# A change to a kernel

A Trainium2 kernel in raw Bass. Each change is traced through the code before it is run; then its result is given, and at the end why.

## The inputs

From the reference program:

~~~python
D_MODEL = 2048
BATCH = 1
SEQ = 512
DEPTH = 1
DEC_BATCH = 8
DEC_SEQ = 4
PAST_LEN = 2048
PAGE_SIZE = 128
A_HEADS = 16
A_HEAD_DIM = 64
A_WIDTH = A_HEADS * A_HEAD_DIM
DECAY_RANK = 64
ICLR_RANK = 64
A_COLS = 4 * A_WIDTH + DECAY_RANK + ICLR_RANK
GN_EPS = 64e-5
B_HEADS = 16
B_KV_HEADS = 4
B_GROUP = B_HEADS // B_KV_HEADS
B_HEAD_DIM = 64
B_WIDTH = B_HEADS * B_HEAD_DIM
B_KV_WIDTH = B_KV_HEADS * B_HEAD_DIM
B_COLS = 2 * B_WIDTH + 6 * B_KV_WIDTH + 3 * B_HEADS
CMP_BLOCK = 32
CMP_STRIDE = 16
SEL_BLOCK = 64
N_SELECT = 16
N_LOCAL = 2
WINDOW = 512
Q_BLOCK = 128
SEL_Q_BLOCK = 16
FORCED_SCORE = 1e4
ATTN_SCALE = B_HEAD_DIM ** -0.5
IN_COLS = A_COLS + B_COLS + 2 * D_MODEL
RMS_EPS = 1e-6
NEG = -1e30
kernel_name = 'hybrid_rwkv7_nsa_step'
~~~

The reference program's inputs, by name, type and shape:

~~~text
x_prompt: float32 [1, 512, 2048]
x_sample: float32 [8, 4, 2048]
cache_cmp_kv: float32 [1, 160, 128, 2, 4, 64]
cache_sel_kv: float32 [1, 160, 128, 2, 4, 64]
cache_win_kv: float32 [1, 8, 512, 2, 4, 64]
state_rwkv: float32 [1, 8, 16, 64, 64]
state_shift: float32 [1, 8, 4224]
page_table: int32 [8, 16]
norm_in: float32 [1, 2048]
w_in: float32 [1, 2048, 11952]
mu_shift: float32 [1, 4224]
w0: float32 [1, 1024]
w_up: float32 [1, 64, 1024]
a0: float32 [1, 1024]
a_up: float32 [1, 64, 1024]
k_k: float32 [1, 1024]
k_a: float32 [1, 1024]
r_k: float32 [1, 16, 64]
gn_w: float32 [1, 1024]
gn_b: float32 [1, 1024]
cmp_pos_k: float32 [1, 32, 64]
cmp_pos_v: float32 [1, 32, 64]
w_cmp_k: float32 [1, 64, 64]
w_cmp_v: float32 [1, 64, 64]
w_pa: float32 [1, 1024, 2048]
w_pb: float32 [1, 1024, 2048]
w_o: float32 [1, 2048, 2048]
norm_out: float32 [2048]
~~~

## The kernel

This version passes the check below. Parts that the changes do not touch are left out, as marked.

~~~python
from contextlib import ExitStack
import numpy as np
import concourse.bass as bass
from concourse import mybir
F32 = mybir.dt.float32
F32R = mybir.dt.float32r
I32 = mybir.dt.int32
ALU = mybir.AluOpType
ACT = mybir.ActivationFunctionType
AX = mybir.AxisListType
P = 128
D_MODEL = 2048
KD = D_MODEL // P
SEQ, DEC_B, DEC_T = 512, 8, 4
NS = DEC_B * DEC_T
NT = SEQ + NS
HALF = NT // 2
# ... lines 18 to 21 left out
HD = 64
KVW = 512
COL_Q, COL_GB, COL_C, COL_S, COL_W = 4224, 5248, 6272, 6784, 7296
COL_GATE = 7808
N_GATE = 48
ROW_M = COL_GATE + P
N_ROWS = ROW_M + 2 * D_MODEL
# ... lines 29 to 32 left out
N_SEL, SEL_BLOCK = 33, 64
G_KV = 4
# ... lines 35 to 41 left out
    def restart():
        eng.sem_clear(sem)
        count[0] = 0
    link.restart = restart
# ... lines 46 to 49 left out
FRONT_CHUNKS, KEY_CHUNKS, PROMPT_CHUNKS = 45, 70, 82
# ... lines 51 to 65 left out
N_RAW, N_SPLIT = 2, 3
class Shared:
    def __init__(self, nc, A, ctx):
        sb = lambda name, shape, dt=F32: ctx.enter_context(nc.sbuf_tensor(name, shape, dt))
# ... lines 70 to 74 left out
        self.ident = sb("ident", [P, P])
        acc = [ctx.enter_context(nc.psum_tensor(f"acc{i}", [P, 2, 512], F32)) for i in range(2)]
# ... lines 77 to 87 left out
        sem = nc.alloc_semaphore
        self.nc, self.A, self.T, self.acc = nc, A, T, acc
        self.w_in = [sem(f"w_in{j}") for j in range(N_RAW)]
        self.w_hi, self.w_lo, self.half_done, self.evac_done = (
            sem(n) for n in ("w_hi", "w_lo", "half_done", "evac_done"))
# ... lines 93 to 119 left out
        hi, lo, acc = T.Wh[h % N_SPLIT], T.Wl[h % N_SPLIT], self.acc[s % 2]
# ... lines 121 to 129 left out
    def evacuate(self, act, s, dst, scale=1.0):
# ... lines 131 to 133 left out
CH = 64
# ... lines 135 to 137 left out
STRIDE = 16
# ... lines 139 to 197 left out
def rwkv(nc, A, T, block):
    place, done_at, out_at, held, bank_of = job_tables()
    with ExitStack() as ctx:
        sb = lambda name, shape: ctx.enter_context(nc.sbuf_tensor(name, shape, F32))
        sem = nc.alloc_semaphore
        bank = ctx.enter_context(nc.psum_tensor("rbank", [P, 4, 512], F32))
        W, acc = T.W.stage(0, FRONT_CHUNKS), T.W.acc
        ident, xh, xl = T.ident, T.xh, T.xl
        epsg, eps = sb("epsg", [P, 1]), sb("eps", [P, 1])
        with ExitStack() as early:
            own = lambda name, shape: early.enter_context(nc.sbuf_tensor(name, shape, F32))
# ... lines 209 to 215 left out
        G = sb("G", [P, 2, NCH, P])
# ... lines 217 to 231 left out
        S, Sd, S_nat = [sb(f"S{j}", [P, P]) for j in range(2)], sb("Sd", [P, P]), sb("S_nat", [P, P])
# ... lines 233 to 240 left out
        x_in, g_ld, ones_set, eps_ready = sem("x_in"), sem("g_ld"), sem("ones_set"), sem("eps_ready")
        squared, ssum, rs_ready, xT_ready = sem("squared"), sem("ssum"), sem("rs_ready"), sem("xT_ready")
        xh_ready, xl_ready = sem("xh_ready"), sem("xl_ready")
        W.x_ready = xl_ready
        consts, wup_in = sem("r_consts"), [sem(f"r_wup{j}") for j in range(2)]
# ... lines 246 to 252 left out
        gated, turned_ready, derived, first_u = (sem("r_" + n) for n in ("gated", "turned_ready", "derived", "first_u"))
# ... lines 254 to 390 left out
                def one(f):
                    dve.wait_ge(scaled, 1 + 4 * p + f + 1)
                    last = mix(in4[:, f, :], u4[:, f, :], par[:, p, MU + f:MU + f + 1], shift[:, p, f, :])
                    last.then_inc(mixed, 1)
# ... lines 395 to 930 left out
def rest(nc, A, T, block):
# ... lines 932 to 934 left out
    CMP = [s for s in KV if ORDER[s] < 53]
    with ExitStack() as ctx:
        sb = lambda name, shape: ctx.enter_context(nc.sbuf_tensor(name, shape, F32))
        ps = lambda name, shape: ctx.enter_context(nc.psum_tensor(name, shape, F32))
        sem = nc.alloc_semaphore
        tpf = [ps(f"b_tpf{i}", [P, 4, P]) for i in range(2)]
        tps, ps_c = ps("b_tps", [P, 512]), ps("b_ps_c", [P, 4, P])
# ... lines 942 to 955 left out
        table_in, rows_in, consts = sem("b_table"), [sem(f"b_rows{j}") for j in range(2)], sem("b_consts")
        x_used, chain, pooled_ready, proj_mm, kv_ready, kv_sent = (
# ... lines 958 to 998 left out
        def _(pool):
            enter(pool)
            for s in KV:
                f = s - FIRST
                pool.wait_ge(full_ev, f + 1)
                src = u_tok[f % 2]
                pool.dma_start(A["u_tok"][:, :, (f + 1) * P:(f + 2) * P], src[:, :, :]).then_inc(tok_out[f % 2], 16)
                if f < 12:
                    dst = A[("p_cmp", "p_sel", "p_win")[f // 4]].rearrange("(t p) c -> p t c", p=P)
# ... lines 1008 to 1019 left out
        def _(act):
            f = nc.scalar.activation
            def evacuate(s):
                c, n = ORDER[s], store_at[s]
                if s in CMP:
                    dst = cpX[:, CMP.index(s), :]
                else:
# ... lines 1027 to 1032 left out
                    dst = ub[n % 4][:, :]
# ... lines 1034 to 1080 left out
        def _(dve):
# ... lines 1082 to 1121 left out
            def prompt_step(k, s):
# ... lines 1123 to 1125 left out
                src = cpX[:, 2 * k:2 * k + 2, 0:SEQ].rearrange("p g (n s) -> p g n s", s=STRIDE)[:, :, :, s]
# ... lines 1127 to 1142 left out
        def _(pe):
            mm = nc.tensor.matmul
            def transposes(s):
# ... lines 1146 to 1153 left out
                src = cpX[:, CMP.index(s), :] if s in CMP else ub[store_at[s] % 4][:, :]
# ... lines 1155 to 1158 left out
            def product(b):
                n = place_of[b]
                if n:
                    pe.wait_ge(kv_ready, n)
                else:
                    pe.wait_ge(consts, 64)
                if b == DEC_B:
                    N = SEQ // STRIDE
                    pe.wait_ge(prompt_ready, 2)
                    for kp in range(2):
                        mm(ps_c[:, kp, 0:N], wbd[:, 0, :], pooled_p[:, kp, :], start=True, stop=True)
                    for kp in range(2, 4):
                        ins = mm(ps_c[0:N, kp, :], pooled_p[:, kp, :], wbd[:, 1, :], start=True, stop=True)
                else:
                    pe.wait_ge(pooled_ready, b + 1)
                    x, k, v = pooled[b % 2], slice(0, HD), slice(HD, P)
                    for g2, rows in enumerate((k, v)):
                        mm(ps_c[rows, 0:2, :], w_kv[k, :], x[k, g2:G_KV:2, :], start=True, stop=True)
                    for g in range(G_KV):
                        ins = mm(ps_c[:, 2 + g // 2, g % 2 * HD:(g % 2 + 1) * HD], x[v, g, :], w_kv[v, :],
                                 start=True, stop=True)
                ins.then_inc(proj_mm, 1)
# ... lines 1181 to 1190 left out
def rwkv_samples(nc, A, ctx):
    sb = lambda name, shape: ctx.enter_context(nc.sbuf_tensor(name, shape, F32))
    sem = nc.alloc_semaphore
    X = sb("sx", [P, DEC_T, 6, HD])
    tab = sb("stab", [P, 5, HD])
    S, prod = (sb(n, [P, HD, HD]) for n in ("sS", "s_prod"))
    w, kraw, sq, kk, b, k2, rk, o, gate = (
# ... lines 1198 to 1201 left out
    loaded, chain, act_done, ready = sem("s_loaded"), sem("s_chain"), sem("s_act_done"), sem("s_ready_in")
# ... lines 1203 to 1263 left out
    def dve_steps(dve):
        link = same_engine(dve, low_chain)
# ... lines 1266 to 1269 left out
        def product(t):
            if t == 0:
                dve.wait_ge(state_in, 16)
            link(vv.tensor_tensor(low(prod), low(S), across(kk, t), ALU.mult))
# ... lines 1274 to 1297 left out
        link = same_engine(dve, chain)
# ... lines 1299 to 1306 left out
        link(stt(out=k2[:, :, :], in0=k2[:, :, :], scalar=1.0, in1=k, op0=ALU.add, op1=ALU.mult))
# ... lines 1308 to 1319 left out
        link = same_engine(dve, chain)
# ... lines 1321 to 1334 left out
N_TILE = SEQ // P
REP = 4
# ... lines 1337 to 1368 left out
def attend_prompt(nc, A, T, block):
    place, done_at, out_at, bank_of, held = prompt_jobs()
    with ExitStack() as ctx:
        sb = lambda name, shape: ctx.enter_context(nc.sbuf_tensor(name, shape, F32))
        sem = nc.alloc_semaphore
# ... lines 1374 to 1381 left out
        gates = sb("a_gates", [P, N_TILE, N_GATE])
        S, PT = ([sb(f"a_{n}{j}", [P, 2, SEQ]) for j in range(2)] for n in ("S", "PT"))
# ... lines 1384 to 1389 left out
        gates_in, gates_ready, zeroed = sem("a_gates_in"), sem("a_gates_ready"), sem("a_zeroed")
# ... lines 1391 to 1394 left out
        chain, sent, stored = sem("a_chain"), sem("a_sent"), [sem(f"a_stored{j}") for j in range(2)]
# ... lines 1396 to 1401 left out
        def taken(eng, *jobs):
# ... lines 1403 to 1406 left out
        def load_row(eng, w):
            g, r = ROWS[w]
            j = w % 2
            row = COL_Q + w * HD
# ... lines 1411 to 1486 left out
        def _(act):
            f = nc.scalar.activation
            highs, evacs = [W.h0 + 2], [W.s0]
            def evacuate(s):
# ... lines 1491 to 1496 left out
                act.dma_start(A["uT"][c * P:c * P + P, :], T.ub[n % 2][:, :]).then_inc(stored[n % 2], 16)
# ... lines 1498 to 1533 left out
            act.dma_start(gates[:, :, :], A["u_tok"][:, :, c:c + N_GATE]).then_inc(gates_in, 16)
# ... lines 1535 to 1540 left out
            act.wait_ge(gates_in, 16)
            f(gates[:, :, :], gates[:, :, :], ACT.Sigmoid).then_inc(gates_ready, 1)
# ... lines 1543 to 1547 left out
            for u in range(NU):
# ... lines 1549 to 1555 left out
                f(PT[u % 2][:, 0, 0:keys(t)], bank[:, bank_of["T0", u], 0:keys(t)], ACT.Copy).then_inc(ev_act, 1)
# ... lines 1557 to 1572 left out
        def _(dve):
            v = nc.vector
            link = same_engine(dve, chain)
            def maxes(u):
                w, t = divmod(u, N_TILE)
                for k in range(2):
                    job = (f"S{k}", u)
                    dve.wait_ge(pe_jobs, done_at[job])
                    v.tensor_tensor_reduce(
                        out=S[u % 2][:, k, 0:keys(t)], in0=bank[:, bank_of[job], 0:keys(t)],
                        in1=bias[w % 2][:, SEQ - keys(t):SEQ], scale=-1.0, scalar=3e38,
                        op0=ALU.add, op1=ALU.min, accum_out=mx[:, u % 4, k:k + 1]).then_inc(ev_dve, 1)
# ... lines 1585 to 1595 left out
            def outs(u):
# ... lines 1597 to 1607 left out
                v.scalar_tensor_tensor(out=out[g % 2][:, t, r, :], in0=o(2), scalar=coef[:, u % 4, 1:2],
                                       in1=part[u % 2][:, :], op0=ALU.mult, op1=ALU.add).then_inc(ev_dve, 1)
# ... lines 1610 to 1638 left out
        def _(pe):
            mm = nc.tensor.matmul
# ... lines 1641 to 1671 left out
            def turn(u):
# ... lines 1673 to 1710 left out
S_WIN, S_SEL, S_WNEW, S_SNEW, S_CMP, S_END = 0, 512, 2560, 2564, 2568, 2696
N_SELECT = 16
N_BP, N_UNIT, N_RING = DEC_B // 2, 5, 6
# ... lines 1714 to 1745 left out
def attend_samples(nc, A, T, block):
    order, place, done_at, out_at, bank_of, held = sample_jobs()
    W = T.W.stage(PROMPT_CHUNKS, N_CHUNK)
    with ExitStack() as ctx:
        sb = lambda name, shape: ctx.enter_context(nc.sbuf_tensor(name, shape, F32))
        sem = nc.alloc_semaphore
# ... lines 1752 to 1757 left out
        bias, S = sb("d_bias", [P, S_END]), sb("d_S", [P, S_WNEW])
# ... lines 1759 to 1762 left out
        lower, gmask = sb("d_lower", [P, N_SEL, N_SEL]), sb("d_gmask", [P, 2])
# ... lines 1764 to 1768 left out
        gates, tok_gates, own_head = sb("d_gates", [P, N_BP, 3]), sb("d_tok_gates", [NS, N_GATE]), sb("d_own_head", [P, 16])
        spread = PT[0][0:NS, 0:N_BP, :]
        row_gates = above[:, 0:12, 0:16]
        acc, o = sb("d_acc", [P, 2, HD]), [sb(f"d_o{j}", [P, HD]) for j in range(2)]
        table_in, bias_in, consts, q_in = sem("d_table_in"), sem("d_bias_in"), sem("d_consts"), sem("d_q_in")
# ... lines 1774 to 1780 left out
        o_ready, sent, chain = sem("d_o_ready"), sem("d_sent"), sem("d_chain")
# ... lines 1782 to 1784 left out
        def taken(eng, *jobs):
# ... lines 1786 to 1789 left out
        KEYS, VALUES = ("W", "K0", "K1", "K2", "K3"), ("PW", "P0", "P1", "P2", "P3")
        UNITS = [(name, bp) for bp in range(N_BP) for name in KEYS + VALUES]
        unit_of = {job: t for t, job in enumerate(UNITS)}
        arrivals = lambda t: 16 * sum(1 if m % N_UNIT == 0 else 4 for m in range(t % N_RING, t + 1, N_RING))
        def load_unit(eng, t, b2):
            bp, n, is_value = t // (2 * N_UNIT), t % N_UNIT, t // N_UNIT % 2
            b, dst = 2 * bp + b2, ring[t % N_RING][:, b2, :, :]
            if n == 0 and is_value:
                eng.dma_start(dst, A["win_v"][b]).then_inc(landed[b2][t % N_RING], 16)
# ... lines 1799 to 1828 left out
        def _(pool):
# ... lines 1830 to 1836 left out
            for dst, src in ((overlap, "overlap"), (gsum, "gsum"), (selc, "selc"), (lower, "lower"), (gmask, "gmask")):
                pool.dma_start(dst[:], A[src]).then_inc(consts, 16)
# ... lines 1839 to 1851 left out
        def _(act):
            f = nc.scalar.activation
            loads, highs, evacs = [W.h0 + 4], [W.h0 + 2], [W.s0]
            def evacuate(s):
# ... lines 1856 to 1861 left out
                act.dma_start(A["uT"][c * P:c * P + P, :], T.ub[n % 2][:, :]).then_inc(stored[n % 2], 16)
# ... lines 1863 to 1878 left out
            def out(job, dst, src):
                background(place[job])
                act.wait_ge(pe_jobs, done_at[job])
                f(dst, src, ACT.Copy).then_inc(ev_act, 1)
# ... lines 1883 to 1895 left out
            def store(bp):
                act.wait_ge(o_ready, bp + 1)
                act.dma_start(A["obS"][bp], o[bp % 2][:, :]).then_inc(sent, 16)
            background(4)
            enter(act)
            for g2 in range(2):
                for gp in range(2):
                    row = COL_Q + (2 * gp + g2) * REP * HD
                    act.dma_start(q_raw[g2 * HD:(g2 + 1) * HD, gp, :, :],
                                  A["uT"][row:row + REP * HD, SEQ:NT].rearrange("(r d) n -> d r n", r=REP)).then_inc(q_in, 16)
            for k, col in enumerate((COL_W, COL_S)):
                act.dma_start(kN[:, k, :, :], A["uT"][col:col + 2 * P, SEQ:NT].rearrange("(g p) n -> p g n", g=2)).then_inc(q_in, 16)
            act.dma_start(tok_gates[:, :], A["u_tail"][1:1 + NS, COL_GATE:COL_GATE + N_GATE]).then_inc(q_in, 16)
# ... lines 1909 to 1913 left out
            for g2 in range(2):
                rows = slice(g2 * HD, (g2 + 1) * HD)
# ... lines 1916 to 1919 left out
            f(tok_gates[:, :], tok_gates[:, :], ACT.Sigmoid).then_inc(gates_ready, 1)
# ... lines 1921 to 1957 left out
        def _(dve):
# ... lines 1959 to 1972 left out
            def small(bp):
# ... lines 1974 to 1976 left out
                tt(Sn[bp % 2][:, 1, :], b[:, P + DEC_T:P + 2 * DEC_T], bias[:, S_SNEW:S_CMP], ALU.add).then_inc(ev_dve, 1)
# ... lines 1978 to 2003 left out
            dve.sem_inc(gates_set, 1)
            dve.wait_ge(bias_in, 16)
            dve.wait_ge(consts, 16 * N_CONSTS)
# ... lines 2007 to 2009 left out
            for bp in range(N_BP):
# ... lines 2011 to 2013 left out
                for n in range(4):
                    a = S_SEL + 512 * n
                    tt(S[:, a:a + 512], got((f"K{n}", bp)), bias[:, a:a + 512], ALU.add).then_inc(ev_dve, 1)
# ... lines 2017 to 2021 left out
                tiles = S[:, S_SEL:S_WNEW].rearrange("p (j k) -> p j k", k=SEL_BLOCK)
# ... lines 2023 to 2052 left out
        def _(pe):
            mm = nc.tensor.matmul
# ... lines 2055 to 2059 left out
            rows = lambda b2, gp: slice(b2 * HD + gp * 32, b2 * HD + gp * 32 + 32)
# ... lines 2061 to 2084 left out
            def turn(b, bp, n):
# ... lines 2086 to 2123 left out
            for bp in range(N_BP):
                ins = mm(bank[:, BANK_A, bp * N_GATE:(bp + 1) * N_GATE], spread[:, bp, :], tok_gates[:, :], start=True, stop=True)
            ins.then_inc(gates_spread, 1)
            pe.wait_ge(consts, 16 * N_CONSTS)
            pe.wait_ge(q_ready, 1)
            pe.wait_ge(gates_set, 1)
            for job in order:
                name, bp = job
                background(place[job])
                if held[job] is not None:
                    taken(pe, held[job])
# ... lines 2135 to 2137 left out
                elif name == "ptc":
                    pe.wait_ge(c_norm, bp + 1)
                    ins = nc.tensor.transpose(b[:, 256:256 + P], Sc[:, :], T.ident[:, :])
                elif name == "imp":
                    taken(pe, ("ptc", bp))
                    ins = mm(b[:, 384:384 + N_SEL], PTc[bp % 2][:, :], overlap[:, :], start=True, stop=True)
                elif name == "imp2":
                    taken(pe, ("imp", bp))
                    ins = mm(b[:, 448:448 + N_SEL], gsum[:, :], imp[:, :], start=True, stop=True)
                elif name in KEYS:
                    ins = scores(b, bp, unit_of[job])
                elif name in ("TW", "T0", "T1", "T2", "T3"):
                    ins = turn(b, bp, ("TW", "T0", "T1", "T2", "T3").index(name))
                elif name == "Tn":
                    pe.wait_ge(n_exp, bp + 1)
                    for k in range(2):
                        ins = nc.tensor.transpose(b[0:DEC_T, k * P:(k + 1) * P], Sn[bp % 2][:, k, :], T.ident[:, :])
                elif name == "Pn":
                    ins = last_values(b, bp)
                else:
                    ins = values(b, bp, VALUES.index(name))
                ins.then_inc(pe_jobs, 1)
            background(SAMPLE_PIECES)
# ... lines 2161 to 2174 stand in the diff
        ident, ones, g_out, eps = sb("m_ident", [P, P]), sb("m_ones", [P, P]), sb("m_g_out", [P, KD]), sb("m_eps", [P, 1])
        own = lambda stack, name, shape, dt: stack.enter_context(nc.sbuf_tensor(name, shape, dt))
        with ExitStack() as place:
            o_hi = own(place, "m_o_hi", [P, KD, NT], F32R)
            with ExitStack() as upper:
                buf = own(upper, "m_buf", [P, KD * NT], F32)
                o_raw = own(upper, "m_o_raw", [P, KD, NT], F32)
                gT = buf[:, 0:KW * NT].rearrange("p (k n) -> p k n", n=NT)
                ob_tok = buf[:, KW * NT:KW * NT + 4096].rearrange("p (t n) -> p t n", t=4)
# ... lines 2184 to 2239 stand in the diff
                pool.dma_start(A["yT"][:, 4 * q:4 * q + 4, :], h[:, 4 * q:4 * q + 4, :]).then_inc(sent, 16)
            pool.wait_ge(sent, 64)
# ... lines 2242 to 2356 stand in the diff
                                       op0=ALU.mult, op1=ALU.mult).then_inc(scaled, 1)
# ... lines 2358 to 2419 stand in the diff
        T = Shared(nc, A, front)
        with nc.Block(no_gpsimd_drain=True) as block:
            for stage in (rwkv, rest, attend_prompt, attend_samples):
                stage(nc, A, T, block)
        nc.clear_and_free_semaphores(nc.allocated_since(before))
        nc.all_engine_barrier()
    merge_and_out(nc, A)
def laid_out(i):
    w = i["w_in"][0].reshape(KD, P, -1).transpose(1, 0, 2)
    w = np.concatenate([w[:, :, :COL_GATE + N_GATE], np.zeros((P, KD, P - N_GATE), np.float32),
                        w[:, :, COL_GATE + N_GATE:]], axis=2)
    w_all = w.reshape(P, 2, KH, N_CHUNK, P).transpose(3, 1, 0, 2, 4)[ORDER].reshape(2 * N_CHUNK, P, KH, P)
    x = np.concatenate([i["x_prompt"].reshape(SEQ, D_MODEL), i["x_sample"].reshape(NS, D_MODEL)])
    per_channel = lambda v: v.reshape(-1, P).T
    out = {
        "x": x,
        "xT": x.T.reshape(KD, P, NT).transpose(1, 0, 2),
        "g_in": per_channel(i["norm_in"][0]),
        "w_all": w_all,
        "par": np.concatenate([i["mu_shift"][0][:4 * A_WIDTH].reshape(4, 8, P).transpose(1, 2, 0)]
# ... lines 2440 to 2443 left out
        "shift": i["state_shift"][0][:, :4 * A_WIDTH].reshape(DEC_B, 4, 8, P).transpose(3, 2, 1, 0),
        "lora_shift": i["state_shift"][0][:, 4 * A_WIDTH:].T,
        "stab": np.stack([np.repeat(i[n][0].reshape(16, HD), DEC_B, axis=0)
                          for n in ("k_k", "k_a", "r_k", "gn_w", "gn_b")], axis=1),
        "state": i["state_rwkv"][0].transpose(1, 0, 2, 3).reshape(P, HD, HD),
        "cmp_rows": i["cache_cmp_kv"][0].reshape(N_POOL, 8, STRIDE, 2, G_KV, HD).transpose(0, 3, 5, 2, 4, 1)
# ... lines 2450 to 2470 left out
def constants():
# ... lines 2472 to 2474 left out
    two = lambda m: np.concatenate([m, m])
# ... lines 2476 to 2490 left out
    row = np.arange(P)
# ... lines 2492 to 2543 left out
    A = {}
    for name, a in arrays.items():
        arrays[name] = a = np.ascontiguousarray(a)
        A[name] = nc.dram_tensor(f"in_{name}", a.shape, mybir.dt.from_np(a.dtype), kind="ExternalInput").ap()
    for name, shape in _OUTS:
        A[name] = nc.dram_tensor(f"out_{name}", shape, F32, kind="ExternalOutput").ap()
    for name, shape in _SCRATCH:
        A[name] = nc.dram_tensor(f"tmp_{name}", shape, F32, kind="Internal").ap()
# ... lines 2552 to 2558 left out
~~~

## The check

Each version is built for the chip and then run in the instruction-level simulator with its race detector on. The run must end, and the outputs must be finite and agree with the reference within bounds. A version can fail by a data race, a semaphore race, a deadlock, NaN or inf, wrong values, a read of memory that it has not written, or a refusal by the build. The simulator fills memory that was never written with NaN and refuses most reads of bytes that still belong to an earlier tile.

## Change 1, to the kernel above

~~~diff
--- before.py
+++ after.py
@@ -2161,14 +2161,15 @@
         T.n_ended, T.pe_end = 4, (W.half_done, W.h1)
 KW = A_WIDTH // P
 N_OUT = D_MODEL // P
+N_HALVES, N_RING_M = 4 * N_OUT, 4
 def merge_and_out(nc, A):
     with ExitStack() as ctx:
         sb = lambda name, shape, dt=F32: ctx.enter_context(nc.sbuf_tensor(name, shape, dt))
         sem = nc.alloc_semaphore
         o_lo = sb("m_o_lo", [P, KD, NT], F32R)
-        w = [sb(f"m_w{j}", [P, KD, P]) for j in range(2)]
-        w_hi, w_lo = ([sb(f"m_w_{n}{j}", [P, KD, P], F32R) for j in range(2)] for n in ("hi", "lo"))
-        gates = [sb(f"m_gates{j}", [P, 2, NT]) for j in range(2)]
+        w = [sb(f"m_w{j}", [P, KW, P]) for j in range(N_RING_M)]
+        w_hi, w_lo = ([sb(f"m_w_{n}{j}", [P, KW, P], F32R) for j in range(N_RING_M)] for n in ("hi", "lo"))
+        gates = [sb(f"m_gates{j}", [P, NT]) for j in range(N_RING_M)]
         prod = sb("m_prod", [P, 2, NT])
         xr, sq = (sb("m_" + n, [P, 2, NT]) for n in ("xr", "sq"))
         oa_s, ob_s = (t[0:NS, :, :].rearrange("p a n -> p (a n)")[:, 0:1024] for t in (xr, sq))
@@ -2184,56 +2185,88 @@
                 sg = o_raw[:, KW:KD, :]
             m_hi, m_lo = (own(place, "m_m_" + n, [P, KD, NT], F32R) for n in ("hi", "lo"))
         h = own(ctx, "m_h", [P, KD, NT], F32)
-        ps = [[ctx.enter_context(nc.psum_tensor(f"m_ps{j}{k}", [P, 2, 512], F32)) for k in range(2)] for j in range(2)]
-        sum_sq = ps[0][1]
-        g_in, ob_in, oa_in, consts = sem("m_g_in"), sem("m_ob_in"), sem("m_oa_in"), sem("m_consts")
+        acc = [ctx.enter_context(nc.psum_tensor(f"m_acc{j}", [P, 2, 512], F32)) for j in range(2)]
+        turn = [ctx.enter_context(nc.psum_tensor(f"m_turn{j}", [P, 512], F32)) for j in range(2)]
+        sum_sq = ctx.enter_context(nc.psum_tensor("m_sum_sq", [P, 2, 512], F32))
+        oa_in, ob_in, g_in = ([sem(f"m_{n}{q}") for q in range(2)] for n in ("oa_in", "ob_in", "g_in"))
+        oa_s_in, ob_s_in, ident_in, g_out_in = (sem("m_" + n) for n in ("oa_s_in", "ob_s_in", "ident_in", "g_out_in"))
+        w_in, gates_in = ([sem(f"m_{n}{j}") for j in range(N_RING_M)] for n in ("w_in", "gates_in"))
+        x_in = [sem(f"m_x_in{j}") for j in range(2)]
+        w_hi_done, w_lo_done, half_done, gated = (sem("m_" + n) for n in ("w_hi_done", "w_lo_done", "half_done", "gated"))
         sig, silu, tps, taken, o_hi_done, o_lo_done = (
             sem("m_" + n) for n in ("sig", "silu", "tps", "taken", "o_hi_done", "o_lo_done"))
-        w_in, gates_in, x_in = ([sem(f"m_{n}{j}") for j in range(2)] for n in ("w_in", "gates_in", "x_in"))
-        w_hi_done, w_lo_done, mm_done, multiplied, m_sum, m_hi_done, m_lo_done = (
-            sem("m_" + n) for n in ("w_hi_done", "w_lo_done", "mm_done", "multiplied", "m_sum", "m_hi_done", "m_lo_done"))
+        multiplied, m_sum, m_hi_done, m_lo_done = (sem("m_" + n) for n in ("multiplied", "m_sum", "m_hi_done", "m_lo_done"))
         added, squared, summed, rooted, scaled, sent = (
             sem("m_" + n) for n in ("added", "squared", "summed", "rooted", "scaled", "sent"))
-        chain, settled, ones_set, gated = sem("m_chain"), sem("m_settled"), sem("m_ones_set"), sem("m_gated")
+        chain, ones_set = sem("m_chain"), sem("m_ones_set")
         block = ctx.enter_context(nc.Block(no_gpsimd_drain=True))
         two = lambda t: t.rearrange("p (a n) -> p a n", a=2)
+        UNITS = 3 * N_OUT
+        first_half = lambda n: n if n < 2 * N_OUT else 2 * n - 2 * N_OUT
+        last_half = lambda n: first_half(n + 1) - 1
+        AHEAD = 2
+        TURN_AT = 3
+        def halves_of(n):
+            first = 0 if n == 0 else first_half(n) + AHEAD
+            return range(first, min(first_half(n + 1) + AHEAD, N_HALVES))
+        def turns_of(n):
+            return (2 * (n - TURN_AT), 2 * (n - TURN_AT) + 1) if 0 <= n - TURN_AT < 4 else ()
         @block.sync
         def _(sp):
-            def weights(c, j):
-                src = A["w_mo"][bass.ds(c, 1)].rearrange("a p k n -> (a p) k n")
-                sp.dma_start(w[j][:, :, :], src).then_inc(w_in[j], 16)
-            def merge_gates(c, j):
-                src = A["uT"][ROW_M:N_ROWS, :].rearrange("(k c p) n -> c p k n", k=2, p=P)[bass.ds(c, 1)]
-                sp.dma_start(gates[j][:, :, :], src.rearrange("a p k n -> (a p) k n")).then_inc(gates_in[j], 16)
-            def residual(n, j):
-                sp.dma_start(xr[:, j, :], A["xT"][:, bass.ds(n, 1), :].rearrange("p a n -> p (a n)"))\
-                    .then_inc(x_in[j], 16)
-            sp.dma_start(ob_tok, A["obN"]).then_inc(ob_in, 16)
-            sp.dma_start(o_raw[:, 0:KW, 0:SEQ], A["oaT"].rearrange("c p n -> p c n")).then_inc(oa_in, 16)
-            for c in range(2):
-                weights(c, c)
-                merge_gates(c, c)
-            with sp.Fori(1, 8) as i:
-                for j in range(2):
-                    c = i * 2 + j
-                    sp.wait_ge(w_lo_done, c - 1)
-                    weights(c, j)
-                    sp.wait_ge(multiplied, c + 1)
-                    merge_gates(c, j)
-            for c in (N_OUT, N_OUT + 1):
-                sp.wait_ge(w_lo_done, c - 1)
-                weights(c, c % 2)
+            def weights(x):
+                if x < 2 * N_OUT:
+                    src = A["w_mo"][x % N_OUT][:, x // N_OUT * KW:(x // N_OUT + 1) * KW, :]
+                else:
+                    c, k = divmod(x - 2 * N_OUT, 2)
+                    src = A["w_mo"][N_OUT + c][:, k * KW:(k + 1) * KW, :]
+                sp.dma_start(w[x % N_RING_M][:, :, :], src).then_inc(w_in[x % N_RING_M], 16)
+            def merge_gates(n):
+                row = ROW_M + n * P
+                sp.dma_start(gates[n % N_RING_M][:, :], A["uT"][row:row + P, :]).then_inc(gates_in[n % N_RING_M], 16)
+            def residual(c):
+                sp.dma_start(xr[:, c % 2, :], A["xT"][:, c, :]).then_inc(x_in[c % 2], 16)
+            for q in range(2):
+                sp.dma_start(o_raw[:, 4 * q:4 * q + 4, 0:SEQ], A["oaT"][4 * q:4 * q + 4].rearrange("c p n -> p c n"))\
+                    .then_inc(oa_in[q], 16)
+                weights(q)
+            for x in range(2, N_RING_M):
+                weights(x)
             for n in range(2):
-                residual(n, n)
-            with sp.Fori(9, 16) as i:
-                for j in range(2):
-                    c = i * 2 + j
-                    sp.wait_ge(w_lo_done, c - 1)
-                    weights(c, j)
-                    sp.wait_ge(added, c - 1 - N_OUT)
-                    residual(c - N_OUT, j)
+                merge_gates(n)
+            for q in range(2):
+                sp.dma_start(ob_tok[:, :, 512 * q:512 * (q + 1)], A["obN"][:, :, 512 * q:512 * (q + 1)]).then_inc(ob_in[q], 16)
+            for n in range(2, N_RING_M):
+                merge_gates(n)
+            residuals = [0]
+            for x in range(N_RING_M, N_HALVES):
+                sp.wait_ge(w_lo_done, x - N_RING_M + 1)
+                weights(x)
+                if x < 2 * N_OUT:
+                    sp.wait_ge(multiplied, x - N_RING_M + 1)
+                    merge_gates(x)
+                elif x >= 2 * N_OUT + N_RING_M and x % 2 and residuals[0] < N_OUT:
+                    c = residuals[0]
+                    if c < 2:
+                        sp.wait_ge(taken, 2 + KW)
+                    else:
+                        sp.wait_ge(added, c - 1)
+                    residual(c)
+                    residuals[0] += 1
+            for c in range(residuals[0], N_OUT):
+                sp.wait_ge(added, c - 1)
+                residual(c)
         @block.gpsimd
         def _(pool):
+            pool.dma_start(oa_s[:, :].rearrange("n (h d) -> n h d", h=16), A["oS"].rearrange("h n d -> n h d"))\
+                .then_inc(oa_s_in, 16)
+            for b in range(DEC_B):
+                src = A["obS"][b // 2, (b % 2) * HD:(b % 2 + 1) * HD, :].rearrange("(g t r) d -> t g (r d)", g=G_KV, t=DEC_T)
+                pool.dma_start(ob_s[b * DEC_T:(b + 1) * DEC_T, :].rearrange("n (g x) -> n g x", g=G_KV), src)\
+                    .then_inc(ob_s_in, 16)
+            for q in range(2):
+                rows = slice(COL_GB + 512 * q, COL_GB + 512 * (q + 1))
+                pool.dma_start(gT[:, 4 * q:4 * q + 4, :], A["uT"][rows, :].rearrange("(c p) n -> p c n", p=P)).then_inc(g_in[q], 16)
+            pool.dma_start(g_out[:, :], A["g_out"]).then_inc(g_out_in, 16)
             nc.gpsimd.memset(ones[:, :], 1.0).then_inc(ones_set, 1)
             for q in range(4):
                 pool.wait_ge(scaled, 4 * q + 4)
@@ -2242,115 +2275,129 @@
         @block.scalar
         def _(act):
             f = nc.scalar.activation
-            act.dma_start(gT, A["uT"][COL_GB:COL_GB + 1024, :].rearrange("(c p) n -> p c n", p=P)).then_inc(g_in, 16)
-            for dst, src in ((ident, "ident"), (g_out, "g_out")):
-                act.dma_start(dst[:, :], A[src]).then_inc(consts, 16)
-            act.dma_start(oa_s[:, :].rearrange("n (h d) -> n h d", h=16), A["oS"].rearrange("h n d -> n h d"))\
-                .then_inc(ob_in, 16)
-            for b in range(DEC_B):
-                src = A["obS"][b // 2, (b % 2) * HD:(b % 2 + 1) * HD, :].rearrange("(g t r) d -> t g (r d)", g=G_KV, t=DEC_T)
-                act.dma_start(ob_s[b * DEC_T:(b + 1) * DEC_T, :].rearrange("n (g x) -> n g x", g=G_KV), src)\
-                    .then_inc(ob_in, 16)
-            act.wait_ge(g_in, 16)
-            f(sg, gT, ACT.Sigmoid).then_inc(sig, 1)
-            def high_part(c, j):
-                act.wait_ge(w_in[j], (c - j) * 8 + 16)
-                act.wait_ge(mm_done, c)
-                f(w_hi[j][:, :, :], w[j][:, :, :], ACT.Copy).then_inc(w_hi_done, 1)
-            act.wait_ge(w_in[0], 16)
-            f(w_hi[0][:, :, :], w[0][:, :, :], ACT.Copy).then_inc(w_hi_done, 1)
-            for c in range(KW):
-                act.wait_ge(taken, c + 1)
-                f(o_hi[:, c, :], o_raw[:, c, :], ACT.Copy)
-                f(o_hi[:, KW + c, :], o_raw[:, KW + c, :], ACT.Copy).then_inc(o_hi_done, 1)
-            with act.Fori(0, 8) as i:
-                for j in range(2):
-                    c = i * 2 + j
-                    act.wait_ge(gates_in[j], i * 16 + 16)
-                    f(gates[j][:, :, :], gates[j][:, :, :], ACT.Sigmoid).then_inc(gated, 1)
-                    high_part(c + 1, 1 - j)
+            act.dma_start(ident[:, :], A["ident"]).then_inc(ident_in, 16)
+            def high_part(x):
+                act.wait_ge(w_in[x % N_RING_M], 16 * (x // N_RING_M + 1))
+                if x >= N_RING_M:
+                    act.wait_ge(half_done, x - N_RING_M + 1)
+                f(w_hi[x % N_RING_M][:, :, :], w[x % N_RING_M][:, :, :], ACT.Copy).then_inc(w_hi_done, 1)
+            def sigmoid(n):
+                act.wait_ge(gates_in[n % N_RING_M], 16 * (n // N_RING_M + 1))
+                f(gates[n % N_RING_M][:, :], gates[n % N_RING_M][:, :], ACT.Sigmoid).then_inc(gated, 1)
+            def o_high(k):
+                f(o_hi[:, k, :], o_raw[:, k, :], ACT.Copy).then_inc(o_hi_done, 1)
+            def square(c):
+                act.wait_ge(added, c + 1)
+                if c >= 2:
+                    act.wait_ge(summed, c - 1)
+                f(sq[:, c % 2, :], h[:, c, :], ACT.Square).then_inc(squared, 1)
+            act.wait_ge(taken, 1)
+            for k in range(KW):
+                if k % 4 == 0:
+                    act.wait_ge(oa_in[k // 4], 16)
+                o_high(k)
+                if k in (1, 3, 5):
+                    high_part((k - 1) // 2)
+            for n in range(UNITS):
+                for x in halves_of(n):
+                    if n or x > 2:
+                        high_part(x)
+                if n < 2 * N_OUT:
+                    sigmoid(n)
+                if 1 <= n < 3:
+                    q = n - 1
+                    act.wait_ge(g_in[q], 16)
+                    f(sg[:, 4 * q:4 * q + 4, :], gT[:, 4 * q:4 * q + 4, :], ACT.Sigmoid).then_inc(sig, 1)
+                for c in turns_of(n):
+                    act.wait_ge(taken, 2 + c + 1)
+                    o_high(KW + c)
+                if N_OUT < n <= 2 * N_OUT:
+                    c = n - 1 - N_OUT
                     act.wait_ge(m_sum, c + 1)
-                    f(m_hi[:, bass.ds(c, 1), :].rearrange("p a n -> p (a n)"), prod[:, 0, :], ACT.Copy)\
-                        .then_inc(m_hi_done, 1)
-            def square(c, j):
-                n = c - N_OUT
-                act.wait_ge(added, n + 1)
-                act.wait_ge(summed, n + 1)
-                src = h[:, n, :] if isinstance(c, int) else h[:, bass.ds(n, 1), :].rearrange("p a n -> p (a n)")
-                f(sq[:, j, :], src, ACT.Square).then_inc(squared, 1)
-            with act.Fori(8, 15) as i:
-                for j in range(2):
-                    c = i * 2 + j
-                    high_part(c + 1, 1 - j)
-                    square(c, j)
-            high_part(31, 1)
-            square(30, 0)
-            square(31, 1)
-            act.wait_ge(summed, 2 + N_OUT)
+                    f(m_hi[:, c, :], prod[:, c % 2, :], ACT.Copy).then_inc(m_hi_done, 1)
+                if n > 2 * N_OUT:
+                    square(n - 1 - 2 * N_OUT)
+            square(N_OUT - 1)
+            act.wait_ge(summed, N_OUT)
             f(two(prod[:, 0, :]), sum_sq[:, :, 0:HALF], ACT.Sqrt, bias=eps[:, 0:1], scale=1.0 / D_MODEL).then_inc(rooted, 1)
         @block.vector
         def _(dve):
             v = nc.vector
             link = same_engine(dve, chain)
             link(v.memset(eps[:, :], RMS_EPS))
-            dve.sem_inc(multiplied, 2)
-            def low_part(c, j):
-                dve.wait_ge(w_hi_done, c + 1)
+            def low_part(x):
+                dve.wait_ge(w_hi_done, x + 1)
+                if x >= N_RING_M:
+                    dve.wait_ge(half_done, x - N_RING_M + 1)
+                j = x % N_RING_M
                 v.tensor_tensor(w_lo[j][:, :, :], w[j][:, :, :], w_hi[j][:, :, :].bitcast(F32), ALU.subtract)\
                     .then_inc(w_lo_done, 1)
-            dve.wait_ge(sig, 1)
-            v.tensor_tensor(gT, gT, sg, ALU.mult).then_inc(silu, 1)
-            low_part(0, 0)
-            dve.wait_ge(silu, 1)
-            dve.wait_ge(oa_in, 16)
-            def o_low(c):
-                dve.wait_ge(o_hi_done, c + 1)
-                for k in (c, KW + c):
-                    ins = v.tensor_tensor(o_lo[:, k, :], o_raw[:, k, :], o_hi[:, k, :].bitcast(F32), ALU.subtract)
-                ins.then_inc(o_lo_done, 1)
-            for c in range(KW):
-                dve.wait_ge(tps, c + 1)
-                p = ps[c % 2]
-                v.tensor_tensor(o_raw[:, KW + c, 0:SEQ], p[0][:, 0, :], gT[:, c, 0:SEQ], ALU.mult)
-                v.tensor_tensor(o_raw[:, KW + c, SEQ:NT], p[1][:, 0, 0:NS], gT[:, c, SEQ:NT], ALU.mult)
-                v.tensor_copy(o_raw[:, c, SEQ:NT], p[1][:, 0, NS:2 * NS]).then_inc(taken, 1)
-                if c:
-                    o_low(c - 1)
-            o_low(KW - 1)
-            dve.wait_ge(o_lo_done, KW)
-            link.restart()
-            with dve.Fori(0, 8) as i:
-                for j in range(2):
-                    c = i * 2 + j
-                    low_part(c + 1, 1 - j)
-                    dve.wait_ge(mm_done, c + 2)
-                    dve.wait_ge(gated, c + 1)
-                    for k in range(2):
-                        ins = v.tensor_tensor(two(prod[:, k, :]), ps[j][k][:, :, 0:HALF], two(gates[j][:, k, :]), ALU.mult)
-                    ins.then_inc(multiplied, 1)
-                    dve.wait_ge(multiplied, c + 3)
-                    v.tensor_tensor(prod[:, 0, :], prod[:, 0, :], prod[:, 1, :], ALU.add).then_inc(m_sum, 1)
-                    dve.wait_ge(m_hi_done, c + 1)
-                    one = lambda t: t[:, bass.ds(c, 1), :].rearrange("p a n -> p (a n)")
-                    v.tensor_tensor(one(m_lo), prod[:, 0, :], one(m_hi).bitcast(F32), ALU.subtract).then_inc(m_lo_done, 1)
-                    dve.wait_ge(m_lo_done, c + 1)
-            def add_residual(c, j):
-                n = c - N_OUT
-                dve.wait_ge(mm_done, c + 2)
-                dve.wait_ge(x_in[j], (n - j) * 8 + 16)
-                dst = h[:, n, :] if isinstance(c, int) else h[:, bass.ds(n, 1), :].rearrange("p a n -> p (a n)")
-                v.tensor_tensor(two(dst), ps[j][0][:, :, 0:HALF], two(xr[:, j, :]), ALU.add).then_inc(added, 1)
-            with dve.Fori(8, 15) as i:
-                for j in range(2):
-                    c = i * 2 + j
-                    low_part(c + 1, 1 - j)
-                    add_residual(c, j)
-            low_part(31, 1)
-            add_residual(30, 0)
-            add_residual(31, 1)
+            def o_low(k):
+                dve.wait_ge(o_hi_done, k + 1)
+                v.tensor_tensor(o_lo[:, k, :], o_raw[:, k, :], o_hi[:, k, :].bitcast(F32), ALU.subtract).then_inc(o_lo_done, 1)
+            def silu_half(q):
+                dve.wait_ge(sig, q + 1)
+                half = slice(4 * q, 4 * q + 4)
+                v.tensor_tensor(gT[:, half, :], gT[:, half, :], sg[:, half, :], ALU.mult).then_inc(silu, 1)
+            def gate_product(n):
+                dve.wait_ge(half_done, last_half(n) + 1)
+                dve.wait_ge(gated, n + 1)
+                dst = o_raw[:, n, :] if n < N_OUT else prod[:, n % 2, :]
+                v.tensor_tensor(two(dst), acc[n % 2][:, :, 0:HALF], two(gates[n % N_RING_M][:, :]), ALU.mult).then_inc(multiplied, 1)
+            def merged(n):
+                c = n - N_OUT
+                if c >= 2:
+                    dve.wait_ge(m_lo_done, c - 1)
+                gate_product(n)
+                dve.wait_ge(multiplied, n + 1)
+                v.tensor_tensor(prod[:, n % 2, :], prod[:, n % 2, :], o_raw[:, c, :], ALU.add).then_inc(m_sum, 1)
+            def merged_low(c):
+                dve.wait_ge(m_hi_done, c + 1)
+                v.tensor_tensor(m_lo[:, c, :], prod[:, c % 2, :], m_hi[:, c, :].bitcast(F32), ALU.subtract).then_inc(m_lo_done, 1)
+            def add_residual(n):
+                c = n - 2 * N_OUT
+                dve.wait_ge(half_done, last_half(n) + 1)
+                dve.wait_ge(x_in[c % 2], 16 * (c // 2 + 1))
+                v.tensor_tensor(two(h[:, c, :]), acc[n % 2][:, :, 0:HALF], two(xr[:, c % 2, :]), ALU.add).then_inc(added, 1)
+            def finish(n):
+                if n < N_OUT:
+                    gate_product(n)
+                elif n < 2 * N_OUT:
+                    merged(n)
+                else:
+                    add_residual(n)
+            dve.wait_ge(tps, 1)
+            v.tensor_copy(o_raw[:, 0:KW, SEQ:NT], turn[0][:, 0:KW * NS].rearrange("p (k n) -> p k n", n=NS)).then_inc(taken, 1)
+            for k in range(KW):
+                o_low(k)
+                if k in (1, 3, 5):
+                    low_part((k - 1) // 2)
+            for n in range(UNITS):
+                for x in halves_of(n):
+                    if n or x > 2:
+                        low_part(x)
+                if 1 <= n < 3:
+                    silu_half(n - 1)
+                if n == TURN_AT:
+                    dve.wait_ge(silu, 2)
+                    dve.wait_ge(tps, 2)
+                    v.tensor_tensor(o_raw[:, KW:KD, SEQ:NT], turn[1][:, 0:KW * NS].rearrange("p (k n) -> p k n", n=NS),
+                                    gT[:, :, SEQ:NT], ALU.mult).then_inc(taken, 1)
+                for c in turns_of(n):
+                    dve.wait_ge(tps, 2 + c + 1)
+                    v.tensor_tensor(o_raw[:, KW + c, 0:SEQ], turn[c % 2][:, :], gT[:, c, 0:SEQ], ALU.mult).then_inc(taken, 1)
+                if n:
+                    finish(n - 1)
+                for c in turns_of(n):
+                    o_low(KW + c)
+                if N_OUT + 2 <= n <= 2 * N_OUT:
+                    merged_low(n - 2 - N_OUT)
+                if n == 2 * N_OUT:
+                    merged_low(N_OUT - 1)
+            finish(UNITS - 1)
             dve.wait_ge(rooted, 1)
             link(v.reciprocal(prod[:, 1, :], prod[:, 0, :]))
-            dve.wait_ge(consts, 32)
+            dve.wait_ge(g_out_in, 16)
             dve.wait_ge(squared, N_OUT)
             for k in range(N_OUT):
                 v.scalar_tensor_tensor(out=h[:, k, :], in0=h[:, k, :], scalar=g_out[:, k:k + 1], in1=prod[:, 1, :],
@@ -2358,62 +2405,61 @@
         @block.tensor
         def _(pe):
             mm = nc.tensor.matmul
-            pe.sem_inc(mm_done, 1)
-            pe.sem_inc(summed, 2)
-            pe.wait_ge(consts, 32)
-            pe.wait_ge(ob_in, 16 * 10)
-            for c in range(KW):
-                if c >= 2:
-                    pe.wait_ge(taken, c - 1)
-                p = ps[c % 2]
-                cols = slice(c * P, (c + 1) * P)
+            def turn_samples(j, src):
+                for c in range(KW):
+                    ins = mm(turn[j][:, c * NS:(c + 1) * NS], src[:, c * P:(c + 1) * P], ident[0:NS, 0:NS], start=True, stop=True)
+                ins.then_inc(tps, 1)
+            def turn_prompt(c):
+                pe.wait_ge(ob_in[c // 4], 16)
+                pe.wait_ge(taken, 1 if c == 0 else 2 if c == 1 else c + 1)
                 for t in range(4):
-                    nc.tensor.transpose(p[0][:, 0, t * P:(t + 1) * P], ob_tok[:, t, cols], ident[:, :])
-                mm(p[1][:, 0, 0:NS], ob_s[:, cols], ident[0:NS, 0:NS], start=True, stop=True)
-                mm(p[1][:, 0, NS:2 * NS], oa_s[:, cols], ident[0:NS, 0:NS], start=True, stop=True).then_inc(tps, 1)
-            pe.wait_ge(o_lo_done, KW)
-            def product(out, j, tiles, x_hi, x_lo):
-                parts = ((w_hi[j], x_hi), (w_hi[j], x_lo), (w_lo[j], x_hi))
+                    ins = nc.tensor.transpose(turn[c % 2][:, t * P:(t + 1) * P], ob_tok[:, t, c * P:(c + 1) * P], ident[:, :])
+                ins.then_inc(tps, 1)
+            def half(x, out, tiles, x_hi, x_lo, start, stop, ready):
+                pe.wait_ge(w_lo_done, x + 1)
+                j = x % N_RING_M
                 for k in tiles:
-                    for n, (a, x) in enumerate(parts):
-                        for half in range(2):
-                            ins = mm(out[:, half, 0:HALF], a[:, k, :], x[:, k, half * HALF:(half + 1) * HALF],
-                                     start=(k == tiles[0] and n == 0), stop=(k == tiles[-1] and n == 2))
-                return ins
-            with pe.Fori(0, 8) as i:
-                for j in range(2):
-                    c = i * 2 + j
-                    pe.wait_ge(w_lo_done, c + 1)
-                    pe.wait_ge(multiplied, c + 1)
-                    pe.sem_inc(settled, 1)
-                    product(ps[j][0], j, range(KW), o_hi, o_lo)
-                    product(ps[j][1], j, range(KW, KD), o_hi, o_lo).then_inc(mm_done, 1)
-            pe.wait_ge(m_lo_done, N_OUT)
-            pe.wait_ge(ones_set, 1)
-            def square_sum(n, j):
-                pe.wait_ge(squared, n + 1)
-                pe.sem_inc(settled, 1)
-                for half in range(2):
-                    ins = mm(sum_sq[:, half, 0:HALF], ones[:, :], sq[:, j, half * HALF:(half + 1) * HALF],
-                             start=(isinstance(n, int) and n == 0), stop=(isinstance(n, int) and n == N_OUT - 1))
+                    if ready is not None:
+                        pe.wait_ge(ready, k + 1)
+                    for m, (a, b) in enumerate(((w_hi, x_hi), (w_hi, x_lo), (w_lo, x_hi))):
+                        for c in range(2):
+                            ins = mm(out[:, c, 0:HALF], a[j][:, k % KW, :], b[:, k, c * HALF:(c + 1) * HALF],
+                                     start=(start and k == tiles[0] and m == 0), stop=(stop and k == tiles[-1] and m == 2))
+                ins.then_inc(half_done, 1)
+            def square_sum(c):
+                pe.wait_ge(squared, c + 1)
+                for k in range(2):
+                    ins = mm(sum_sq[:, k, 0:HALF], ones[:, :], sq[:, c % 2, k * HALF:(k + 1) * HALF],
+                             start=(c == 0), stop=(c == N_OUT - 1))
                 ins.then_inc(summed, 1)
-            def y_chunk(c, j):
-                pe.wait_ge(w_lo_done, c + 1)
-                if isinstance(c, int) and c < N_OUT + 2:
-                    pe.wait_ge(multiplied, 2 + N_OUT)
+            lower, upper = range(KW), range(KW, KD)
+            pe.wait_ge(ident_in, 16)
+            pe.wait_ge(oa_s_in, 16)
+            turn_samples(0, oa_s)
+            for n in range(UNITS):
+                if n == TURN_AT:
+                    pe.wait_ge(ob_s_in, 16 * DEC_B)
+                    turn_samples(1, ob_s)
+                for c in turns_of(n):
+                    turn_prompt(c)
+                if n >= 2:
+                    if n - 2 < 2 * N_OUT:
+                        pe.wait_ge(multiplied, n - 1)
+                    else:
+                        pe.wait_ge(added, n - 1 - 2 * N_OUT)
+                out, x = acc[n % 2], first_half(n)
+                if n < 2 * N_OUT:
+                    half(x, out, lower if n < N_OUT else upper, o_hi, o_lo, True, True, o_lo_done if n in (0, N_OUT) else None)
                 else:
-                    pe.wait_ge(added, c - 1 - N_OUT)
-                pe.sem_inc(settled, 1)
-                product(ps[j][0], j, range(KD), m_hi, m_lo).then_inc(mm_done, 1)
-            y_chunk(16, 0)
-            y_chunk(17, 1)
-            square_sum(0, 0)
-            with pe.Fori(9, 16) as i:
-                for j in range(2):
-                    c = i * 2 + j
-                    y_chunk(c, j)
-                    square_sum(c - N_OUT - 1, 1 - j)
-            square_sum(N_OUT - 1, 1)
+                    ready = m_lo_done if n == 2 * N_OUT else None
+                    half(x, out, lower, m_hi, m_lo, True, False, ready)
+                    half(x + 1, out, upper, m_hi, m_lo, False, True, ready)
+                c = n - 2 * N_OUT - 1
+                if c == 0:
+                    pe.wait_ge(ones_set, 1)
+                if c >= 0:
+                    square_sum(c)
+            square_sum(N_OUT - 1)
 def program(nc, A):
     with ExitStack() as front:
         before = nc.snapshot_sems()
~~~

### Trace

1. The hunks, in order.
- Constants: `N_HALVES, N_RING_M = 64, 4`. `w`, `w_hi`, `w_lo` become four half-chunk slots and `gates` four `[P, NT]` slots.
- PSUM: `acc` (2x2 banks), `turn` (2x1) and `sum_sq` (2) replace `ps`. The semaphore list is renewed, and helpers `first_half`, `last_half`, `halves_of`, `turns_of` appear.
- sync: unrolled loads of half weights, gates and residuals, with oaT and obN in two parts.
- gpsimd: takes over the loads of oa_s, ob_s, gT and g_out.
- scalar: high parts, sigmoids, `o_high`, `m_hi` and squares, unrolled over 48 units.
- vector: gate products parked in `o_raw`, merging, low parts, residuals. `link.restart` is removed.
- tensor: sample and prompt turns, halves, square sums. The seed increments on `mm_done`, `summed` and `multiplied` and the increments of `settled` are removed.

2. Space. `w` was 2 x 8192 B and is 4 x 4096 B, with `w_hi` and `w_lo` alike. `gates` was 2 x 4352 B and is 4 x 2176 B. SBUF is unchanged. PSUM is 4+2+2 = 8 banks, exactly the eight per partition that the Trainium skill gives. Each accumulator half, 272 fp32, sits inside its own bank.

3. Index helpers. `first_half`: 0→0, 31→31, 32→32, 33→34, 47→62, 48→64. `halves_of`: 0→0..2, 1→3, 31→33, 32→34,35, 46→62,63, 47→none. Every half appears once. Halves 0 to 2 are skipped in the loop by `if n or x > 2` because the preludes issue them at k = 1, 3, 5. `turns_of`: 3→0,1 up to 6→6,7.

4. Weight ring. `weights(x)` waits `w_lo_done >= x-3`, so low part x-4 is done. That low part itself waited for `w_hi_done`, so both readers of the slot are finished. `high_part(x)` waits `half_done >= x-3`. Could it overwrite `w_hi` while the low part still reads it? The PE's half x-4 started only after `wait_ge(w_lo_done, x-3)`, so no. `w_lo` is guarded by the same `half_done` wait.

5. Gates. `merge_gates(x)` waits `multiplied >= x-3`, the product of unit x-4, which is the slot's last reader. Row `ROW_M + n*P` matches the old k=n//16, c=n%16 layout. The k-th half of `w_mo[n%16]` goes with the same n. The products wait on `gated >= n+1`, incremented in unit order by one engine.

6. Start of the pipeline. The PE waits for ident and oa_s, writes `turn[0]`, tps=1. DVE copies the sample columns, taken=1. ACT then waits for `oa_in[k // 4]` and issues `o_high(k)`. `o_low(k)` waits `o_hi_done >= k+1`, which carries both the DMA and the copied columns. The PE's half 0 waits `w_lo_done` 1 and `o_lo_done` k+1. DVE issues low part 0 after `o_low(1)`, and ACT issues high part 0 after `o_high(1)`. The orders agree and no cycle forms.

7. Turns. At n=3 the PE writes ob_s into `turn[1]` (tps=2). Prompt turn 0 into `turn[0]` waits taken 1 and gives tps=3; turn 1 into `turn[1]` waits taken 2; turn 2 waits taken 3. DVE waits tps 2, then 3, 4, reaching taken 2, 3, 4. Each bank is emptied before its next write. At n=3 DVE first needs low part 5, hence half 1, which the PE issued before the turns. The end is tps=10, taken=10.

8. Do `sg` and the products collide in `o_raw[:, 8:16]`? ACT writes `sg` at n=1,2, and DVE reads it in `silu_half`. At n=3 `wait_ge(silu, 2)` precedes the overwrite, so this also orders DVE's own later read of `gT`. `o_high(8+c)` waits `taken >= 3+c`, and `o_low` follows through `o_hi_done`. Unit 16 waits `o_lo_done` 9 to 16.

9. Parked products. `gate_product(n)` for n<16 writes `o_raw[:, n, :]` at loop n+1. Chunk 0 is overwritten at n=1, after `o_low(0)`, and half_done 1 implies the PE saw `o_lo_done` 8. Chunks 8 to 15 are overwritten from n=9; their last `o_low` is at n=6.
Is a parked product destroyed early? `upper` has closed before `m_hi` and `m_lo` are allocated, and the sizes are equal, so a stack layout puts `m_hi` on `buf` and `m_lo` on `o_raw`, chunk for chunk. `merged_low(c)` writes `m_lo[:, c]` after `m_hi_done >= c+1`, which follows `m_sum`, the increment of the instruction that reads `o_raw[:, c]`. The aliased chunk is dead by then. `m_hi` begins at n=17, when gT and ob_tok are finished (n=6).

10. `prod`. Slot n%2 equals c%2. `merged` waits `m_lo_done >= c-1`, so both readers of c-2 are done. Its add waits `multiplied >= n+1`, which answers the skill's warning that the DVE drain does not protect a same-engine read after write. That wait also covers the read of `o_raw[:, c]`.

11. Accumulators. Unit n waits `multiplied >= n-1`; unit 33 needs 32, unit 34 needs added 1. In unit 32 and later, `start` is set only in the first half at k=0, m=0, and the second half continues with start False; nothing else writes that bank between, since turns and sums have their own. `sum_sq` starts at c=0 and continues without another start in its banks.

12. Second phase. Unit 32 waits `m_lo_done` 1..16. DVE issues `merged_low(14)` and `(15)` at n=32, after `finish(31)`. ACT's `m_hi` 15 is also at n=32, behind high parts 34 and 35, which need only half 31. No cycle.
`h` lies on `o_hi`; its first write waits `half_done >= 34`, past the last `o_hi` reader, half 31.

13. Residuals. x=37,39,..63 issue c=0..13; the tail issues 14, 15. For c=2 at x=41 sync waits added 1, which is `finish(32)` in loop 33, needing weights only to 37. For c=13 at x=63 it waits added 12, `finish(43)` in loop 44, needing weights to 59. `finish(32+c)` needs residual c, issued after weights 37+2c, already due. `xr` held oa_s; `taken >= 10` covers the PE's read.

14. Squares. `square(c)` waits added c+1 and summed c-1; the PE sums c in unit 33+c after the halves are counted, so `half_done` does not wait for ACT. Unit 47 does sum 14 and the tail sum 15, with added 16. `sq` held ob_s, read long before. The sqrt waits `summed` 16, and the removed seeds match the rebased counts.

15. Does the dropped restart harm `link`? The old restart stood before the vector loops. The new code has no loop register and only two links, so a running count serves. The body of `same_engine` is partly left out; its count is simply no longer reset here. The final scaling waits g_out_in and squared 16.

16. Operands. GpSimd issues only DMAs and an SBUF memset. Each vector instruction has at most one PSUM input. The ob_s loads share one semaphore, but the wait is for all 128. The g_out, gT, oa_s and ob_s loads are each waited for.

17. Weighing. No fault was found. The riskiest access is the parked product in `o_raw` under the aliasing `m_lo`, closed by `dve.wait_ge(m_hi_done, c + 1)`. The remaining doubt is the long chain of unrolled waits. The forecast is that it passes.

Verdict before the run: it passes the check (chance of passing: 88 in 100).

### Result

The version passed the check. It also gave the right result on a Trainium2 chip.

## Why change 1 passed

A near version failed with a data race:

~~~text
RaceCondition: Single-core race (core 0)
READ(m_m_lo) without proper synchronization with prior op WRITE(m_m_lo) which is DVE instruction #2331, but this READ is only synchronized with DVE instructions through #2327.
Prior Instruction I-30502 : DVE TensorTensor wait:S[m_m_hi_done]>=16 out=[dt.float32r@m_m_lo_set+8160:[[8704, 128], [1, 544]]] in=[dt.float32@m_prod_set+544:[[1088, 128], [1, 544]], dt.float32@m_m_hi_set+8160:[[8704, 128], [1, 544]]] op=AluOpType.subtract  update:S[m_m_lo_done]++1
[cut]
~~~

From that version to this one:

~~~diff
--- before.py
+++ after.py
@@ -2391,5 +2391,5 @@
                 for c in turns_of(n):
                     o_low(KW + c)
-                if n > N_OUT + 1 and n <= 2 * N_OUT + 1:
+                if N_OUT + 2 <= n <= 2 * N_OUT:
                     merged_low(n - 2 - N_OUT)
                 if n == 2 * N_OUT:
~~~

The easiest place to break is the last merged low part. `merged_low` runs two chunks behind, and the sixteenth is issued out of pattern by `if n == 2 * N_OUT: merged_low(N_OUT - 1)`. The line that keeps it right is `if N_OUT + 2 <= n <= 2 * N_OUT:`: n = 18..32 gives chunks 0..14, and the extra call at n = 32 gives chunk 15. That is sixteen writes and sixteen increments of `m_lo_done`, so the tensor engine's wait for 16 at k = 15 covers every write of `m_lo`.

The near version's bound `n <= 2 * N_OUT + 1` also runs n = 33, which calls `merged_low(15)` again. Its message shows it: the write is at `m_m_lo_set+8160`, and 8160 = 15 x 544; the wait is `m_m_hi_done>=16`; the source is `m_prod_set+544`, slot 1. The read is ordered only through DVE #2327, the write is #2331. Likely #2327 is the first chunk 15, followed by low parts 36 and 37, the residual add of unit 32, then the duplicate. The wait for 16 was already met, so nothing orders the seventeenth write against the read in the message. The deciding rule is the message's: a write must be ordered with the read. The duplicate would probably store equal bytes; its effect on a chip is not run.

The trace in hindsight. Step 12 comes nearest to deciding: it puts `merged_low(14)` and `merged_low(15)` at n = 32 and has unit 32 wait for `m_lo_done` 1 to 16. It did not check that no call repeats at n = 33, the point on which the near version fails. Step 17 names another risk, the parked product under `m_lo`.

Step 14 is false in "so `half_done` does not wait for ACT": each half waits `w_lo_done`, whose low part waits for ACT's `w_hi_done`, and unit 34's halves also queue behind `square_sum(0)`, which waits `squared` 1. The absence of a cycle still holds.

The pass settles the doubt about the unrolled waits in the simulator. Step 9 assumed a stack layout and step 15 a partly left-out `same_engine`.

To carry over. When a software-pipelined loop lags its writes and issues the last one by a separate line, list the indices of both conditions and check that each chunk is written once and the increments equal the reader's final wait.
